# A change to a kernel

A Trainium2 kernel in raw Bass. Each change is traced through the code before it is run; then its result is given, and at the end why.

## The inputs

From the reference program:

~~~python
D_MODEL = 1024
BATCH = 1
SEQ = 256
DEPTH = 2
CTX_LEN = 256
GRID_W = 64
HEAD_DIM = 64
ROPE_THETA = 10000.0
EPS = 1e-6
NEG_INF = -1e30
D_FF = 2816
N_BRANCH = 4
BRANCH_W = 256
WA_Q_HEADS = 4
WA_KV_HEADS = 2
WA_WINDOW = 128
WA_BLOCK = 128
NA_HEADS = 4
NA_ROWS = 8
NA_COLS = 16
NA_QCOLS = 16
NA_KCOLS = 32
GA_Q_HEADS = 4
GA_KV_HEADS = 2
GA_BLOCK = 128
SSM_HEADS = 4
SSM_HEAD_DIM = 64
SSM_GROUPS = 2
SSM_STATE = 128
SSM_CONV = 5
SSM_CHUNK = 128
SSM_INNER = SSM_HEADS * SSM_HEAD_DIM
SSM_CONV_CH = SSM_INNER + 2 * SSM_GROUPS * SSM_STATE
IN_SIZES = (WA_Q_HEADS * HEAD_DIM, WA_KV_HEADS * HEAD_DIM, WA_KV_HEADS * HEAD_DIM,
            NA_HEADS * HEAD_DIM, NA_HEADS * HEAD_DIM, NA_HEADS * HEAD_DIM,
            GA_Q_HEADS * HEAD_DIM, GA_KV_HEADS * HEAD_DIM, GA_KV_HEADS * HEAD_DIM,
            SSM_INNER, SSM_CONV_CH, 2 * SSM_HEADS,
            N_BRANCH * D_MODEL)
kernel_name = 'hybrid_flow_backbone'
~~~

The reference program's inputs, by name, type and shape:

~~~text
x: float32 [1, 256, 1024]
c: float32 [1, 1024]
ctx: float32 [1, 256, 1024]
c_ctx: float32 [1024]
w_mod: float32 [2, 1024, 9216]
b_mod: float32 [2, 9216]
norm_ffn1: float32 [2, 1024]
ffn1_w_gate: float32 [2, 1024, 2816]
ffn1_w_up: float32 [2, 1024, 2816]
ffn1_w_down: float32 [2, 2816, 1024]
norm_mix: float32 [2, 1024]
w_in: float32 [2, 1024, 6920]
b_gate: float32 [2, 4096]
attn_sink: float32 [2, 4]
na_rpb: float32 [2, 4, 15, 31]
qk_norm_q: float32 [2, 64]
qk_norm_k: float32 [2, 64]
ssm_conv_w: float32 [2, 5, 768]
ssm_conv_b: float32 [2, 768]
ssm_dt_bias: float32 [2, 2, 4]
ssm_a_log: float32 [2, 2, 4]
ssm_d: float32 [2, 4]
ssm_norm: float32 [2, 256]
w_branch: float32 [2, 4, 256, 1024]
w_out: float32 [2, 1024, 1024]
norm_ffn2: float32 [2, 1024]
ffn2_w_gate: float32 [2, 1024, 2816]
ffn2_w_up: float32 [2, 1024, 2816]
ffn2_w_down: float32 [2, 2816, 1024]
final_norm: float32 [1024]
~~~

## The kernel

This version passes the check below. Parts that the changes do not touch are left out, as marked.

~~~python
from contextlib import ExitStack
import math
import numpy as np
import concourse.bass as bass
from concourse import mybir
F32 = mybir.dt.float32
F32R = mybir.dt.float32r
ALU = mybir.AluOpType
ACT = mybir.ActivationFunctionType
AX_X = mybir.AxisListType.X
P = 128
LAYERS = 2
D = 1024
DC = D // P
LAT, CTX = 256, 256
TOK = LAT + CTX
FF = 2816
HD = 64
# ... lines 19 to 46 left out
CONST_COLS = {}
# ... lines 48 to 58 left out
        lo, hi = CONST_COLS[name]
# ... lines 60 to 87 left out
    pos = np.arange(LAT)
# ... lines 89 to 96 left out
class Signal:
# ... lines 98 to 100 left out
    def done(self, ins, step=None):
        ins.then_inc(self.sem, self.by)
        self.count += self.by
        self.values[self.name, step] = self.count
    def mark(self, step):
        self.values[self.name, step] = self.count
    def wait(self, eng, step):
        eng.wait_ge(self.sem, self.values.get((self.name, step), self.by))
class Unit:
    def __init__(self, kind, rows, dmas, wide=False):
        self.kind, self.rows, self.dmas, self.wide = kind, rows, dmas, wide
SLOTS = 4
SLOT_ROWS = 8
PARTS = [(0, 8), (8, 6), (14, 8)]
MOD_FIRST = 16
AHEAD = 3
STORED = 3 * DC
EARLY = STORED + AHEAD
# ... lines 119 to 124 left out
PORTIONS = {(0, "in"): (0, 2 * DC, (0,), ()), (0, "gate"): (2 * DC, 3 * DC, (), (0,)), (0, "rest"): (3 * DC, 9 * DC, (1, 2), (1, 2)),
            (1, "in"): (0, 5 * DC, (0, 1), (0,)), (1, "rest"): (5 * DC, 9 * DC, (2,), (1, 2))}
def portion_group(l, portion):
    return [g for g, at in enumerate(MAC_GROUPS) if at[0] == l and at[1] < PORTIONS[l, portion][1]][-1]
HALVED = [(0, (1, 2)), (0, "out"), (0, (2, 2)), (1, (1, 2))]
def sweep_halves(l, name):
# ... lines 131 to 136 stand in the diff
    units, first = [], {}
    def stage(name, n, kind, rows, dmas=1):
        first[name] = len(units)
        units.extend(Unit(kind, rows, dmas) for _ in range(n))
# ... lines 141 to 143 left out
        for ffn in (1, 2):
# ... lines 145 to 162 left out
    for u, unit in enumerate(units):
        unit.slot = u % SLOTS
        count[unit.slot] += 16 * unit.dmas
        unit.loaded = count[unit.slot]
        unit.product = products
        products += unit.kind == "product"
    return units, first
def build(nc, values, x, c, ctx_tokens, c_ctx, w_mod, b_mod, norm_ffn1, ffn1_w_gate, ffn1_w_up, ffn1_w_down,
# ... lines 171 to 173 left out
    units, first = plan_units()
    product_units = [u for u, unit in enumerate(units) if unit.kind == "product"]
    quads = [units[first[at]].product for l in range(LAYERS) for at in (("up", l, 1, 0), ("in", l)) + ((("up", l, 2, 0),) if l + 1 < LAYERS else ())]
    w_slot, w_before, w_next, w_last, turn = [], [], {}, {}, 0
# ... lines 178 to 186 left out
        w_next[n] = n + 2 if not place else n + 4 if place[0] < 2 else None
    ffn_weights = {1: (ffn1_w_gate, ffn1_w_up, ffn1_w_down), 2: (ffn2_w_gate, ffn2_w_up, ffn2_w_down)}
    with ExitStack() as ctx:
        def sb(name, shape, dt=F32, where=ctx):
            return where.enter_context(nc.sbuf_tensor(name, shape, dt))
        def signal(name, by=1):
            return Signal(nc, ctx, name, values, by)
        X = sb("X", [P, DC, TOK])
        h_hi = sb("h_hi", [P, DC, TOK], F32R)
        h_lo = sb("h_lo", [P, DC, TOK], F32R)
        raw = [sb(f"raw{s}", [P, SLOT_ROWS, P]) for s in range(SLOTS)]
        w_hi = [sb(f"w_hi{s}", [P, SLOT_ROWS, P], F32R) for s in range(2)]
        w_lo = [sb(f"w_lo{s}", [P, SLOT_ROWS, P], F32R) for s in range(2)]
# ... lines 200 to 209 left out
        wa = sb("wa", [P, 2, TOK])
        wb = sb("wb", [P, 2, TOK])
# ... lines 212 to 235 left out
        with ExitStack() as region:
            inner_hi = sb("inner_hi", [P, 8, TOK], F32R, region)
            inner_lo = sb("inner_lo", [P, 8, TOK], F32R, region)
# ... lines 239 to 245 left out
        with ExitStack() as region:
            Q = sb("Q", [P, 8, TOK], F32, region)
# ... lines 248 to 265 left out
        bank = [ctx.enter_context(nc.psum_tensor(f"bank{b}", [P, TOK], F32)) for b in range(8)]
        def const(name):
            lo, hi = CONST_COLS[name]
# ... lines 269 to 272 left out
        unit_done = ctx.enter_context(nc.semaphore("unit_done"))
        hi_made = ctx.enter_context(nc.semaphore("hi_made"))
        lo_made = ctx.enter_context(nc.semaphore("lo_made"))
        hi_used = ctx.enter_context(nc.semaphore("hi_used"))
        silu_done = ctx.enter_context(nc.semaphore("silu_done"))
# ... lines 278 to 283 stand in the diff
        mac_dve = signal("mac_dve")
        mac_pool = signal("mac_pool")
# ... lines 286 to 322 left out
        h_hi_made = signal("h_hi_made")
# ... lines 324 to 346 left out
        gate_open = signal("gate_open")
# ... lines 348 to 351 left out
        merged = signal("merged")
        merged_last = signal("merged_last")
        merged_lo = signal("merged_lo")
# ... lines 355 to 358 left out
        ssm_read = signal("ssm_read")
# ... lines 360 to 379 left out
        def source_turn(last_layer, step):
            return (0, 1, 2, 3, 5, 6, 7, 8)[step] if last_layer else 2 * step
# ... lines 382 to 386 left out
        def gates_at(last_layer, t):
            per = 2 if last_layer else 1
            return range(min(max(per * t, 0), EARLY), min(max(per * (t + 1), 0), EARLY))
# ... lines 390 to 396 left out
        def mixer_turns(last_layer):
            return -(-EARLY // (2 if last_layer else 1))
        spreads = (wa, spread_odd)
        def gate_slot(d, k):
            if d % 4 == 0:
                return nbias[:, k, :, :].rearrange("p t c -> p (t c)")
# ... lines 403 to 414 stand in the diff
            return (h // 2 * HD, P + h * HD, 3 * P + h // 2 * HD)[br]
        def dve_link(dve, ins):
# ... lines 417 to 424 left out
        def in_tokens(l, c):
            return tokens(l, "q") if c in QCHUNKS or c >= SC_ else TOK
# ... lines 427 to 459 left out
        def token_units(l, part):
            rows = PARTS[part][1]
# ... lines 462 to 479 left out
        mac_after, sum_after, copy_after, turn_after, mac_slot = {}, {}, {}, {}, {}
        for (l, ffn), groups in MAC_PHASES.items():
            u0 = first["up", l, ffn, 0]
            pace = (first["down", l, ffn, 2] - u0) / len(groups)
            for i, g in enumerate(groups):
                for h in range(DC // 2):
                    mac_slot[g, h] = (i * (DC // 2) + h) % 3
                    mac_after.setdefault(u0 + int(pace * (i + h / (DC // 2))), []).append((g, h))
# ... lines 488 to 494 stand in the diff
                v = w[l].rearrange("(c p) n -> p c n", p=P)
                if rows is not None:
                    v = v[:, row0:row0 + rows, :]
                return v[:, :, bass.ds(col, P)]
            def load(u, i, per, *sources):
                unit = units[u]
                if u >= SLOTS or not isinstance(i, int):
                    old = units[u - SLOTS + per[0]]
                    if old.kind == "mod":
                        sp.wait_ge(unit_done, u - SLOTS + 1 + i * per[0])
                    else:
                        sp.wait_ge(lo_made, old.product - per[1] + 1 + i * per[1])
                for rows, src in sources:
                    sp.dma_start(raw[unit.slot][:, rows[0]:rows[1], :], src).then_inc(loaded[unit.slot], 16)
# ... lines 509 to 520 left out
            for l in range(LAYERS):
                if l == 0:
                    for j in range(MOD_FIRST):
                        unit = units[first["mod"] + j]
                        if j >= SLOTS:
                            sp.wait_ge(unit_done, j - SLOTS + 1)
                        sp.dma_start(raw[unit.slot][:, :, :].rearrange("p r c -> p (r c)").rearrange("p (k n) -> p k n", k=2),
                                     w_mod[0].rearrange("(k p) n -> p k n", p=P)[:, 2 * (j % 4):2 * (j % 4) + 2, j // 4 * 4 * P:(j // 4 + 1) * 4 * P]
                                     ).then_inc(loaded[unit.slot], 16)
                for ffn in (1, 2):
# ... lines 531 to 545 left out
                    for part, (c0, n) in enumerate(PARTS):
# ... lines 547 to 553 left out
                        if by_tokens(l, (ffn, part)):
                            for u, half, a in token_units(l, part):
                                unit = units[u]
# ... lines 557 to 568 left out
        def split_hi(act, n):
            if n is None or n >= len(product_units):
                return
            unit, before = units[product_units[n]], w_before[n]
            act.wait_ge(loaded[unit.slot], unit.loaded)
            if before is not None:
                act.wait_ge(hi_used, before + 1)
                act.wait_ge(lo_made, before + 1)
            act.activation(w_hi[w_slot[n]][:, 0:unit.rows, :], raw[unit.slot][:, 0:unit.rows, :], ACT.Copy).then_inc(hi_made, 1)
        def split_lo(dve, n):
            if n is None or n >= len(product_units):
                return
            unit, before = units[product_units[n]], w_before[n]
            dve.wait_ge(hi_made, n + 1)
            if before is not None:
                dve.wait_ge(unit_done, product_units[before] + 1)
            dve.tensor_tensor(w_lo[w_slot[n]][:, 0:unit.rows, :], raw[unit.slot][:, 0:unit.rows, :],
                              w_hi[w_slot[n]][:, 0:unit.rows, :].bitcast(F32), ALU.subtract).then_inc(lo_made, 1)
# ... lines 587 to 592 left out
                body(n_turns - 1)
        def at(u0, j, i):
# ... lines 595 to 617 stand in the diff
                pe.wait_ge(hi_made, unit.product + 1)
                for k in range(DC):
                    pe.matmul(psum, w_hi[s][:, k, :], h_hi[:, k, 0:n], start=(k == 0), stop=False)
                    mm = pe.matmul(psum, w_hi[s][:, k, :], h_lo[:, k, 0:n], start=False, stop=False)
                mm.then_inc(hi_used, 1)
            def lo_pass(u, psum, n):
                unit = units[u]
                s = w_slot[unit.product]
                pe.wait_ge(lo_made, unit.product + 1)
                for k in range(DC):
# ... lines 628 to 634 stand in the diff
            def branch_product(l, d, n):
                u = first["branch", l, d]
                unit = units[u]
                s = w_slot[unit.product]
                pe.wait_ge(hi_made, unit.product + 1)
                pe.wait_ge(lo_made, unit.product + 1)
                if d > 0 and d != 6:
                    merging.wait(pe, (l, d - 1 if d < 7 else 5, 3))
                for k in range(4):
                    psum = branch_bank(d, k)[:, 0:n]
# ... lines 645 to 650 left out
                    if k == 3:
                        mm.then_inc(hi_used, 1)
# ... lines 653 to 656 left out
                mm.then_inc(unit_done, 1)
            def first_pair(a, b, n, key):
                pe.wait_ge(lo_made, units[a].product + 1)
                for st in streams(n):
                    pair_pass((a, b), st, st == streams(n)[-1], (bank[0], bank[1]), 2 if st == streams(n)[-1] else 4, key)
            def first_quad(u0, n, key):
                for st in streams(n):
                    last = st == streams(n)[-1]
                    if key == (0, 1) and st == 0:
                        pe.wait_ge(lo_made, units[u0].product + 1)
# ... lines 667 to 672 left out
            def pair_pass(pair, st, last, banks, behind, key):
                cols = stream_cols(st)
# ... lines 675 to 697 left out
            def h_rhs(n):
                return lambda k: (h_hi[:, k, 0:n], h_lo[:, k, 0:n])
# ... lines 700 to 755 left out
            def up(l, ffn, part, n):
                u0, c0 = first["up", l, ffn, part], inner_first[l, ffn, part]
                for i in range(PARTS[part][1] // 2):
                    start = 0
                    if part == 0 and i == 0:
                        for j in range(2):
                            pe.wait_ge(silu_done if j == 0 else inner_made, c0)
# ... lines 763 to 767 left out
                    for j in range(start, 4):
                        if by_tokens(l, (ffn, part)) and (part, i, j) == (0, 0, 3):
                            pe.wait_ge(res_copied, 1)
# ... lines 771 to 777 stand in the diff
                key, n = next_norm(l, name)
                if key and (l, name) in HALVED and d == DC:
                    sum_squares(key, 0)
                if key and (l, name) not in HALVED and d == DC - 1:
# ... lines 782 to 789 left out
            def down_by_tokens(l, part):
                rows = PARTS[part][1]
                last_part = part == len(PARTS) - 1
                before = inner_first[l, 2, part]
                if part == 0:
                    pe.wait_ge(res_copied, len(RES_BANKS))
                for u, half, a in token_units(l, part):
                    s = w_slot[units[u].product]
                    wide_hi, wide_lo = (w[s][:, :, :].rearrange("p r c -> p (r c)").rearrange("p (k n) -> p k n", k=2) for w in (w_hi, w_lo))
                    pe.wait_ge(hi_made, units[u].product + 1)
                    last = last_part and a == rows // 2 - 1
                    def hi_terms(t):
                        for k in range(2):
                            c = 2 * a + k
                            if half == 0 and t == 0:
                                pe.wait_ge(inner_lo_made, before + c + 1)
# ... lines 806 to 815 left out
                    if last:
                        pe.wait_ge(lo_made, units[u].product + 1)
                        hi_terms(0)
                        tokens_done.done(lo_terms(0), (0, half))
                        hi_terms(1).then_inc(hi_used, 1)
                        mm = lo_terms(1)
                    else:
                        hi_terms(0)
                        hi_terms(1).then_inc(hi_used, 1)
                        pe.wait_ge(lo_made, units[u].product + 1)
                        lo_terms(0)
                        mm = lo_terms(1)
                    mm.then_inc(unit_done, 1)
            def down(l, ffn, part, n):
                if by_tokens(l, (ffn, part)):
                    return down_by_tokens(l, part)
                u0, a0 = first["down", l, ffn, part], add_first[l, (ffn, part)]
                rows = PARTS[part][1]
                last = inner_first[l, ffn, part] + rows
                for d in range(sweep_steps(l, (ffn, part))):
# ... lines 836 to 843 stand in the diff
            def prepare(l, step, i):
                if step == "qk":
                    n = in_tokens(l, NORMED[i])
# ... lines 847 to 915 left out
            for l in range(LAYERS):
# ... lines 917 to 943 left out
                for pos, c in enumerate(IN_ORDER):
                    if pos >= 4:
                        projected.wait(pe, (l, IN_ORDER[pos - 4]))
                    if pos == 0:
                        const_loads.wait(pe, "all")
# ... lines 949 to 955 stand in the diff
                n_tasks = len(tasks)
                n = tokens(l, "q")
                def score(t):
                    br, i, st, qt = tasks[t]
                    keys = slice(0, TOK) if st == 0 else slice(LAT, TOK)
                    for hh in range(2):
                        if t >= 1:
                            exped.wait(pe, (l, t - 1, hh))
                        rows = slice(HD * hh, HD * hh + HD)
# ... lines 965 to 982 left out
                def mix(job):
                    br, i, st, _ = tasks[2 * job]
# ... lines 985 to 1000 left out
                def state_output(step, g, s):
                    if step == 4:
                        ssm_read.wait(pe, (l, "y", 0))
# ... lines 1004 to 1015 left out
                for t in range(mixer_turns(last_layer)):
                    if 1 <= t <= n_tasks:
                        turn(t - 1)
                    if t < n_tasks:
# ... lines 1020 to 1027 stand in the diff
                            found = source_at(last_layer, t - 1)
                            if found:
                                state_output(*found)
# ... lines 1031 to 1033 left out
                            if t == last_source + 4:
                                for g in range(2):
# ... lines 1036 to 1042 stand in the diff
                        gate_open.wait(pe, (l, STORED + j - 1))
                        hi_pass(first["gate", l, j], bank[6][:, 0:n], n)
                        lo_pass(first["gate", l, j], bank[6][:, 0:n], n)
                    if d == 6:
                        gate_open.wait(pe, (l, STORED + DC - 1))
                    branch_product(l, d, n)
                u0, a0 = first["out", l], add_first[l, "out"]
                for d in range(sweep_steps(l, "out")):
                    pe.wait_ge(added, a0 + d - 1)
                    cols = stream_cols(d // DC) if (l, "out") in HALVED else slice(0, n)
                    if d == 0:
# ... lines 1054 to 1061 stand in the diff
                n = tokens(l, "ffn2")
                for part in range(len(PARTS)):
# ... lines 1064 to 1066 left out
        def _(act):
# ... lines 1068 to 1094 left out
            def up(l, ffn, part, n):
                u0, c0 = first["up", l, ffn, part], inner_first[l, ffn, part]
                n0 = units[u0].product
                def body(i):
                    straight = isinstance(i, int)
                    for j in range(4):
                        _, ii, per = at(u0, j, i)
                        c = c0 + j // 2
                        split_hi(act, w_next[n0 + 4 * i + j])
                        if j % 2 == 0:
                            act.wait_ge(unit_done, u0 + j + 1 + i * 4)
                            if not (straight and c + 2 * i < 2):
# ... lines 1107 to 1114 stand in the diff
                            copy_residual(4 * i + j - 1)
                        copy_rows(u0 + 4 * i + j)
                for i in range(PARTS[part][1] // 2):
                    body(i)
            def copy_rows(u):
                for g in copy_after.get(u, ()):
# ... lines 1121 to 1124 left out
                    act.activation(mac_rows[g % 2][:, 0:n], bank[6][:, 0:n], ACT.Copy).then_inc(mac_rows_copied, 1)
            def copy_residual(at_bank):
                t, half, b = RES_BANKS[at_bank]
                res_turned.wait(act, b)
                act.activation(res[:, t, half_cols(half)], bank[b][:, :], ACT.Copy).then_inc(res_copied, 1)
# ... lines 1130 to 1166 left out
            def copy_modulation(i):
                act.wait_ge(unit_done, first["mod"] + 4 * i + 4)
                if i >= 2:
                    act.wait_ge(mod_turned, i - 1)
                act.activation(scores[:, i % 2, :], row_bank(i)[:, :], ACT.Copy).then_inc(mod_copied, 1)
            def block_splits(l, name, u0):
                key, n = next_norm(l, name)
                halved = (l, name) in HALVED
# ... lines 1175 to 1184 stand in the diff
                                split_hi(act, n)
                        if halved and d == DC:
                            norm_root(key, 0)
                        if halved and d >= DC:
# ... lines 1189 to 1243 left out
            for l in range(LAYERS):
# ... lines 1245 to 1304 left out
                def open_gate(idx, written, psum):
                    k, d = idx // DC, idx % DC
                    act.wait_ge(unit_done, written + 1)
                    if idx < STORED:
                        if idx >= 2:
                            gates_stored[idx % 2].wait(act, (l, idx - 2))
                        dst = gstage[:, idx % 2, :]
                    else:
                        if d == 2:
                            gates_stored[0].wait(act, (l, STORED - 2))
                        if d == 3:
                            gates_stored[1].wait(act, (l, STORED - 1))
                        if d >= 4:
                            merged.wait(act, (l, d - 4))
                        dst = last_gate(d)
                    gate_open.done(act.activation(dst[:, 0:n], psum, ACT.Tanh, scale=0.5,
                                                  bias=vec1[:, l, V_BGATE + idx:V_BGATE + idx + 1]), (l, idx))
# ... lines 1322 to 1359 left out
                def store_y(job):
                    br, i, st, _ = tasks[2 * job]
# ... lines 1362 to 1374 left out
                n0 = units[first["gates", l]].product
                last_source = source_turn(last_layer, 7)
# ... lines 1377 to 1383 stand in the diff
                        exponents(t)
                    now = gates_at(last_layer, t)
# ... lines 1386 to 1399 left out
                    if t == root_turn(last_layer) and last_layer:
                        ssm_root()
# ... lines 1402 to 1408 stand in the diff
                        act.wait_ge(unit_done, first["gate", l, DC - 1] + 1)
                    h_hi_made.done(act.activation(h_hi[:, k, 0:n], Q[:, k, 0:n], ACT.Copy), (l, "merged", k))
                def split_merged_last(st):
                    k, cols = DC - 1, stream_cols(st)
                    merged_last.wait(act, (l, st))
                    h_hi_made.done(act.activation(h_hi[:, k, cols], Q[:, k, cols], ACT.Copy), (l, "merged", k, st))
                for d in range(DC):
                    j = d + AHEAD
                    if j < DC:
                        split_hi(act, w_next[units[first["gate", l, j]].product])
                        open_gate(STORED + j, first["gate", l, j], bank[6][:, 0:n])
# ... lines 1420 to 1426 stand in the diff
                n = tokens(l, "ffn2")
                if last_layer:
# ... lines 1429 to 1438 left out
        def _(dve):
            def link(ins):
                dve_link(dve, ins)
            def split_h(key, n, source, k):
                h_hi_made.wait(dve, (*key, k))
                h_made.done(dve.tensor_tensor(h_lo[:, k, 0:n], source, h_hi[:, k, 0:n].bitcast(F32), ALU.subtract), (*key, k))
# ... lines 1445 to 1455 left out
            def norm_scale(key, k, st):
                if k >= 2:
                    h_hi_made.wait(dve, (*key, k - 2, st))
# ... lines 1459 to 1461 left out
            def norm_lo(key, k, st):
                normed.wait(dve, (*key, k, st))
                h_hi_made.wait(dve, (*key, k, st))
# ... lines 1465 to 1478 left out
            def up(l, ffn, part, n):
                u0, c0 = first["up", l, ffn, part], inner_first[l, ffn, part]
                n0 = units[u0].product
                def body(i):
                    straight = isinstance(i, int)
                    for j in range(4):
                        _, ii, per = at(u0, j, i)
                        c = c0 + j // 2
                        b = (j // 2) % 2
                        split_lo(dve, w_next[n0 + 4 * i + j])
                        if j % 2 == 1:
                            dve.wait_ge(unit_done, u0 + j + 1 + i * 4)
# ... lines 1491 to 1502 stand in the diff
                    if (l, ffn, part, i) == (0, 1, 0, 3):
                        modulation_vectors(0, "gate")
            def multiply_add(u):
                for g, h in mac_after.get(u, ()):
# ... lines 1507 to 1512 left out
                    for k in (2 * h, 2 * h + 1):
# ... lines 1514 to 1516 left out
                        else:
                            mac_dve.wait(dve, (g, k - 1))
                            ins = dve.scalar_tensor_tensor(out=acc, in0=row, scalar=cact[:, k, 0:1], in1=acc, op0=ALU.mult, op1=ALU.add)
                        mac_dve.done(ins, (g, k))
            def add_block(l, name, u0, n, gate_i):
                key, _ = next_norm(l, name)
# ... lines 1523 to 1529 stand in the diff
                    dve.wait_ge(unit_done, u0 + d + 1)
                    for st in [d // DC] if halved else streams(n):
                        ins = dve.scalar_tensor_tensor(out=X[:, d % DC, stream_cols(st)], in0=bank[4 + d % 2][:, stream_cols(st)],
# ... lines 1533 to 1539 stand in the diff
                    if halved and d >= DC:
                        norm_scale(key, d - DC, 0)
# ... lines 1542 to 1548 left out
            def add_tokens(t, half):
# ... lines 1550 to 1554 left out
                else:
                    dve.wait_ge(unit_done, token_units(LAYERS - 1, 2)[4 * half + 3][0] + 1)
# ... lines 1557 to 1562 left out
            def finish_tokens(t):
# ... lines 1564 to 1569 left out
                dve.tensor_scalar(res[:, t, half_cols(1)], scaled[1][:, t, :], ssq[:, t, 3:4], None, ALU.mult).then_inc(dves_finished, 1)
# ... lines 1571 to 1671 left out
            for l in range(LAYERS):
# ... lines 1673 to 1810 left out
                def merge_last(st):
                    d, cols = DC - 1, stream_cols(st)
                    if st == 0:
                        add_last(2, slice(0, nq))
                        dve.wait_ge(unit_done, first["branch", l, d] + 1)
# ... lines 1816 to 1818 left out
                for d in range(DC):
# ... lines 1820 to 1822 left out
                    gate_open.wait(dve, (l, STORED + d))
                    for k in range(4 if d < DC - 1 else 3):
# ... lines 1825 to 1827 left out
                        else:
                            dve.wait_ge(unit_done, first["branch", l, d] + 1)
                        if d == DC - 1 and k == 2:
                            add_last(1, slice(0, nq))
                        to = Q[:, d, 0:nq] if k == 0 else gate
                        merging.done(dve.scalar_tensor_tensor(out=to, in0=gate, scalar=1.0, in1=branch_bank(d, k)[:, 0:nq],
# ... lines 1834 to 1851 stand in the diff
                    norm_block((l, 2), range(1))
                else:
# ... lines 1854 to 1861 left out
        def _(pool):
# ... lines 1863 to 1932 left out
            def mixer_transfers(l):
# ... lines 1934 to 1948 left out
                def add_branches(d):
                    for k in range(1, 4):
                        merging.wait(pool, (l, d, k))
                        gate = (gate_slot(d, k) if k < 3 else last_gate(d))[:, 0:n]
                        ins = pool.tensor_tensor(Q[:, d, 0:n], Q[:, d, 0:n], gate, ALU.add)
                        if k < 3:
# ... lines 1955 to 1960 stand in the diff
                        decayed.wait(pool, (l, 7))
                        spread_rows(1)
                    gate_open.wait(pool, (l, idx))
# ... lines 1964 to 1974 left out
                        gates_loaded[d % 4].done(pool.dma_start(gate_slot(d, k)[:, 0:n], gate_rows[l, k * DC + d, :, 0:n]), (l, d))
                for d in range(4):
# ... lines 1977 to 1989 stand in the diff
                    squares.wait(pool, (key, 0, st))
                    for k in range(1, DC - 1):
# ... lines 1992 to 1994 left out
                        before = wa[:, 0, stream_cols(st)] if k == 1 else wb[:, 1, stream_cols(st)]
# ... lines 1996 to 2021 left out
def kernel(**inputs):
# ... lines 2023 to 2029 left out
    for _ in range(2):
        nc = _bacc.Bacc("TRN2", target_bir_lowering=False, num_devices=1)
        args = [nc.dram_tensor(n, a.shape, _mybir.dt.from_np(a.dtype), kind="ExternalInput").ap() for n, a in arrays.items()]
        for i, (shape, dtype) in enumerate(_OUTS):
            args.append(nc.dram_tensor(f"out_{i}_dram", shape, _mybir.dt.from_np(_np.dtype(dtype)), kind="ExternalOutput").ap())
# ... lines 2035 to 2037 left out
~~~

## The check

Each version is built for the chip and then run in the instruction-level simulator with its race detector on. The run must end, and the outputs must be finite and agree with the reference within bounds. A version can fail by a data race, a semaphore race, a deadlock, NaN or inf, wrong values, a read of memory that it has not written, or a refusal by the build. The simulator fills memory that was never written with NaN and refuses most reads of bytes that still belong to an earlier tile.

## Change 1, to the kernel above

~~~diff
--- before.py
+++ after.py
@@ -131,6 +131,8 @@
     return 2 if (l, name) in HALVED else 1
 def by_tokens(l, name):
     return l == LAYERS - 1 and name in [(2, part) for part in range(len(PARTS))]
+def ends_in_halves(l, ffn, part, j):
+    return (l, (ffn, part)) in HALVED and j == 2 * PARTS[part][1] - 1
 def sweep_steps(l, name):
     return PARTS[name[1]][1] if by_tokens(l, name) else DC * sweep_halves(l, name)
 def plan_units():
@@ -278,6 +280,9 @@
         inner_made = ctx.enter_context(nc.semaphore("inner_made"))
         inner_hi_made = ctx.enter_context(nc.semaphore("inner_hi_made"))
         inner_lo_made = ctx.enter_context(nc.semaphore("inner_lo_made"))
+        half_inner = signal("half_inner")
+        half_hi = signal("half_hi")
+        half_lo = signal("half_lo")
         added = ctx.enter_context(nc.semaphore("added"))
         mod_copied = ctx.enter_context(nc.semaphore("mod_copied"))
         wm_loaded = [signal(f"wm_loaded{s}", 16) for s in range(3)]
@@ -403,12 +408,17 @@
             return probs[:, k, :] if d % 4 == 1 else more_gates[:, 3 * (d % 4 - 2) + k, :]
         def last_gate(j):
             return (wa[:, 0, :], wa[:, 1, :], gstage[:, 0, :], gstage[:, 1, :])[j % 4]
-        def gate_bank(idx, n):
+        def late_gates(last_layer, t):
+            return source_turn(last_layer, 7) + 4 <= t < mixer_turns(last_layer)
+        def gate_bank(last_layer, idx, n):
+            t = idx // (2 if last_layer else 1)
             at = (idx % 2) * LAT if n == LAT else 0
-            return bank[6][:, at:at + n]
-        POOL_LOW = 3
+            return bank[7 if late_gates(last_layer, t) and t % 2 == 1 else 6][:, at:at + n]
+        POOL_LOW = (0, 1, 2, 4, 6)
         def halves_at(d):
-            return {4: range(0, 3), 5: range(3, 4), 6: range(4, 5), 7: range(5, 6)}.get(d, ())
+            return {4: (0, 1, 2), 5: (3,), 6: (4,), 7: (5, 6)}.get(d, ())
+        def lows_at(d):
+            return {5: (3,), 6: (5,)}.get(d, ())
         def branch_bank(d, k):
             return bank[(4, 5, 7, 6)[k]] if d == 6 else bank[k]
         def value_column(br, h):
@@ -488,7 +498,7 @@
                 at_unit = u0 + int(pace * (i + 1)) + 2
                 sum_after.setdefault(at_unit, []).append(g)
                 copy_after.setdefault(at_unit + 1, []).append(g)
-                turn_after.setdefault(at_unit + 2, []).append(g)
+                turn_after.setdefault(at_unit + 3, []).append(g)
         @block.sync
         def _(sp):
             def columns(w, l, col, rows=None, row0=0):
@@ -595,23 +605,34 @@
             return (u0 + 4 * i + j, 0, (0, 0)) if isinstance(i, int) else (u0 + j, i, (4, 4))
         @block.tensor
         def _(pe):
-            def product(u, i, per, *terms):
+            def product(u, i, per, psum, rows, rhs):
                 unit = units[u]
                 s = w_slot[unit.product]
                 pe.wait_ge(hi_made, unit.product + 1 + i * per[1])
-                for psum, row0, rows, rhs, before in terms:
-                    for k in range(rows):
-                        if before:
-                            before(k)
-                        hi, lo = rhs(k)
-                        pe.matmul(psum, w_hi[s][:, row0 + k, :], hi, start=(k == 0), stop=False)
-                        mm = pe.matmul(psum, w_hi[s][:, row0 + k, :], lo, start=False, stop=False)
+                for k in range(rows):
+                    hi, lo = rhs(k)
+                    pe.matmul(psum, w_hi[s][:, k, :], hi, start=(k == 0), stop=False)
+                    mm = pe.matmul(psum, w_hi[s][:, k, :], lo, start=False, stop=False)
                 mm.then_inc(hi_used, 1)
                 pe.wait_ge(lo_made, unit.product + 1 + i * per[1])
-                for psum, row0, rows, rhs, _ in terms:
-                    for k in range(rows):
-                        mm = pe.matmul(psum, w_lo[s][:, row0 + k, :], rhs(k)[0], start=False, stop=(k == rows - 1))
+                for k in range(rows):
+                    mm = pe.matmul(psum, w_lo[s][:, k, :], rhs(k)[0], start=False, stop=(k == rows - 1))
                 mm.then_inc(unit_done, 1)
+            def product_behind(u, psum, rows, rhs, ready):
+                unit = units[u]
+                s = w_slot[unit.product]
+                pe.wait_ge(hi_made, unit.product + 1)
+                for k in range(rows):
+                    if k == rows - 1:
+                        pe.wait_ge(lo_made, unit.product + 1)
+                        for j in range(rows - 1):
+                            pe.matmul(psum, w_lo[s][:, j, :], rhs(j)[0], start=False, stop=False)
+                    ready(k)
+                    hi, lo = rhs(k)
+                    pe.matmul(psum, w_hi[s][:, k, :], hi, start=(k == 0), stop=False)
+                    mm = pe.matmul(psum, w_hi[s][:, k, :], lo, start=False, stop=False)
+                mm.then_inc(hi_used, 1)
+                pe.matmul(psum, w_lo[s][:, rows - 1, :], rhs(rows - 1)[0], start=False, stop=True).then_inc(unit_done, 1)
             def hi_pass(u, psum, n):
                 unit = units[u]
                 s = w_slot[unit.product]
@@ -628,7 +649,7 @@
                     mm = pe.matmul(psum, w_lo[s][:, k, :], h_hi[:, k, 0:n], start=False, stop=(k == DC - 1))
                 mm.then_inc(unit_done, 1)
             def merged_low(l, k):
-                if k < POOL_LOW:
+                if k in POOL_LOW:
                     merged_lo.wait(pe, (l, k))
                 else:
                     h_made.wait(pe, (l, "merged", k) if k < DC - 1 else (l, "merged", k, 0))
@@ -771,7 +792,7 @@
                         if i > 0:
                             read = silu_done if j % 2 == 0 else inner_made
                             pe.wait_ge(read, i * 2 + (c0 + j // 2 - 1))
-                        product(*at(u0, j, i), (bank[j][:, 0:n], 0, DC, h_rhs(n), None))
+                        product(*at(u0, j, i), bank[j][:, 0:n], DC, h_rhs(n))
                         turn_macs(u0 + 4 * i + j)
                         sum_macs(u0 + 4 * i + j)
             def between(l, name, d):
@@ -836,8 +857,19 @@
                     if a0 + d >= 2:
                         pe.wait_ge(added, a0 + d - 1)
                     cols = stream_cols(d // DC) if (l, (ffn, part)) in HALVED else slice(0, n)
-                    product(u0 + d, 0, (0, 0), (bank[4 + d % 2][:, cols], 0, rows, lambda k: (inner_hi[:, k, cols], inner_lo[:, k, cols]),
-                                                (lambda k: pe.wait_ge(inner_lo_made, last - rows + k + 1)) if d == 0 else None))
+                    def inner_rhs(k):
+                        return inner_hi[:, k, cols], inner_lo[:, k, cols]
+                    def inner_ready(k):
+                        if k == rows - 1 and (l, (ffn, part)) in HALVED:
+                            half_lo.wait(pe, (l, ffn, part))
+                        else:
+                            pe.wait_ge(inner_lo_made, last - rows + k + 1)
+                    if d == DC:
+                        pe.wait_ge(inner_lo_made, last)
+                    if d == 0:
+                        product_behind(u0, bank[4][:, cols], rows, inner_rhs, inner_ready)
+                    else:
+                        product(u0 + d, 0, (0, 0), bank[4 + d % 2][:, cols], rows, inner_rhs)
                     turn_macs(u0 + d)
                     sum_macs(u0 + d)
                     between(l, (ffn, part), d)
@@ -949,7 +981,7 @@
                         pe.wait_ge(inner_made, inner_first[l, 1, 2] + PARTS[2][1])
                         first_quad(u0, TOK, (l, "mix"))
                     if pos >= 4:
-                        product(u0 + pos, 0, (0, 0), (bank[pos % 4][:, 0:in_tokens(l, c)], 0, DC, h_rhs(in_tokens(l, c)), None))
+                        product(u0 + pos, 0, (0, 0), bank[pos % 4][:, 0:in_tokens(l, c)], DC, h_rhs(in_tokens(l, c)))
                     for step, i in PREP.get(pos, ()):
                         prepare(l, step, i)
                 tasks = attention_tasks(last_layer)
@@ -1020,8 +1052,12 @@
                         score(t)
                     for j, idx in enumerate(gates_at(last_layer, t)):
                         if j == 0 and idx >= 1:
-                            gate_open.wait(pe, (l, idx - 1))
-                        hi_pass(first["gates", l] + idx, gate_bank(idx, n), n)
+                            if late_gates(last_layer, t):
+                                ssm_read.wait(pe, (l, "y", 1))
+                                gate_open.wait(pe, (l, gates_at(last_layer, t - 2)[-1]))
+                            else:
+                                gate_open.wait(pe, (l, idx - 1))
+                        hi_pass(first["gates", l] + idx, gate_bank(last_layer, idx, n), n)
                         if j == 0:
                             if t >= 2 and t % 2 == 0 and t // 2 <= n_tasks // 2:
                                 mix(t // 2 - 1)
@@ -1036,7 +1072,7 @@
                                     squares.wait(pe, (l, "ssm", g))
                                     mm = pe.matmul(bank[5][:, 0:n], const("ones"), wb[:, g, 0:n], start=(g == 0), stop=(g == 1))
                                 prep_done.done(mm, (l, "ssm"))
-                        lo_pass(first["gates", l] + idx, gate_bank(idx, n), n)
+                        lo_pass(first["gates", l] + idx, gate_bank(last_layer, idx, n), n)
                 for d in range(DC):
                     if d + AHEAD < DC:
                         j = d + AHEAD
@@ -1054,8 +1090,12 @@
                         merging.wait(pe, (l, 6, 3))
                     if (l, "out") in HALVED and d == DC:
                         h_made.wait(pe, (l, "merged", DC - 1, 1))
-                    product(u0 + d, 0, (0, 0), (bank[4 + d % 2][:, cols], 0, DC, lambda k: (h_hi[:, k, cols], h_lo[:, k, cols]),
-                                                (lambda k: merged_low(l, k)) if d == 0 else None))
+                    def merged_rhs(k):
+                        return h_hi[:, k, cols], h_lo[:, k, cols]
+                    if d == 0:
+                        product_behind(u0, bank[4][:, cols], DC, merged_rhs, lambda k: merged_low(l, k))
+                    else:
+                        product(u0 + d, 0, (0, 0), bank[4 + d % 2][:, cols], DC, merged_rhs)
                     between(l, "out", d)
                 if last_layer:
                     turn_residual(l)
@@ -1107,8 +1147,13 @@
                                 act.wait_ge(inner_made, i * 2 + (c - 1))
                             act.activation(wa[:, (j // 2) % 2, 0:n], bank[j][:, 0:n], ACT.Silu).then_inc(silu_done, 1)
                         if j % 2 == 1:
+                            cols = slice(0, n)
+                            if ends_in_halves(l, ffn, part, 4 * i + j):
+                                half_inner.wait(act, (l, ffn, part))
+                                half_hi.done(act.activation(inner_hi[:, 2 * i + 1, 0:LAT], wb[:, 1, 0:LAT], ACT.Copy), (l, ffn, part))
+                                cols = slice(LAT, n)
                             act.wait_ge(inner_made, i * 2 + (c + 1))
-                            act.activation(inner_hi[:, bass.ds(i * 2 + j // 2, 1), 0:n], wb[:, (j // 2) % 2:(j // 2) % 2 + 1, 0:n],
+                            act.activation(inner_hi[:, bass.ds(i * 2 + j // 2, 1), cols], wb[:, (j // 2) % 2:(j // 2) % 2 + 1, cols],
                                            ACT.Copy).then_inc(inner_hi_made, 1)
                         scale_rows(u0 + 4 * i + j)
                         if by_tokens(l, (ffn, part)) and part == 0 and 1 <= 4 * i + j <= 4:
@@ -1175,10 +1220,14 @@
                 for d in range(sweep_steps(l, name)):
                     if key and d == 0:
                         act.activation(early_root[:, n_roots[key]:n_roots[key] + 1], eps_col[:, 0:1], ACT.Sqrt)
-                    split_hi(act, w_next[units[u0 + d].product])
+                    narrow_end = key and not halved and d == DC - 1
+                    if not narrow_end:
+                        split_hi(act, w_next[units[u0 + d].product])
                     if key:
                         act.wait_ge(added, add_first[l, name] + d + 1)
                         square(key, d % DC, d // DC)
+                        if narrow_end:
+                            split_hi(act, w_next[units[u0 + d].product])
                         if halved and d == sweep_steps(l, name) - 1:
                             n = units[u0 + d].product + 3
                             if n - 2 in quads:
@@ -1377,7 +1426,7 @@
                 last_turn = mixer_turns(last_layer) - 1
                 for t in range(last_turn + 1):
                     for idx in gates_at(last_layer, t - 1):
-                        open_gate(idx, first["gates", l] + gates_at(last_layer, t - 1)[-1], gate_bank(idx, n))
+                        open_gate(idx, first["gates", l] + gates_at(last_layer, t - 1)[-1], gate_bank(last_layer, idx, n))
                     if 1 <= t <= n_tasks:
                         copy_turned(t - 1)
                     if t < n_tasks:
@@ -1402,7 +1451,7 @@
                     for idx in now[1:]:
                         split_hi(act, w_next[n0 + idx])
                 for idx in gates_at(last_layer, last_turn):
-                    open_gate(idx, first["gates", l] + EARLY - 1, gate_bank(idx, n))
+                    open_gate(idx, first["gates", l] + EARLY - 1, gate_bank(last_layer, idx, n))
                 def split_merged(k):
                     merged.wait(act, (l, k))
                     if k == 0:
@@ -1420,7 +1469,6 @@
                     for k in halves_at(d):
                         split_merged(k)
                     split_hi(act, w_next[units[first["branch", l, d]].product])
-                split_merged(DC - 2)
                 for st in streams(n):
                     split_merged_last(st)
                 block_splits(l, "out", first["out", l])
@@ -1491,12 +1539,20 @@
                             dve.wait_ge(silu_done, i * 2 + (c + 1))
                             if not (straight and c + 2 * i < 2):
                                 dve.wait_ge(inner_lo_made, i * 2 + (c - 1))
-                            dve.tensor_tensor(wb[:, b, 0:n], bank[j][:, 0:n], wa[:, b, 0:n], ALU.mult).then_inc(inner_made, 1)
+                            cols = slice(0, n)
+                            if ends_in_halves(l, ffn, part, 4 * i + j):
+                                half_inner.done(dve.tensor_tensor(wb[:, 1, 0:LAT], bank[3][:, 0:LAT], wa[:, 1, 0:LAT], ALU.mult), (l, ffn, part))
+                                cols = slice(LAT, n)
+                            dve.tensor_tensor(wb[:, b, cols], bank[j][:, cols], wa[:, b, cols], ALU.mult).then_inc(inner_made, 1)
+                            if ends_in_halves(l, ffn, part, 4 * i + j):
+                                half_hi.wait(dve, (l, ffn, part))
+                                half_lo.done(dve.tensor_tensor(inner_lo[:, 2 * i + 1, 0:LAT], wb[:, 1, 0:LAT],
+                                                               inner_hi[:, 2 * i + 1, 0:LAT].bitcast(F32), ALU.subtract), (l, ffn, part))
                         if j % 2 == 1:
                             dve.wait_ge(inner_hi_made, i * 2 + (c + 1))
                             at_chunk = bass.ds(i * 2 + j // 2, 1)
-                            dve.tensor_tensor(inner_lo[:, at_chunk, 0:n], wb[:, b:b + 1, 0:n],
-                                              inner_hi[:, at_chunk, 0:n].bitcast(F32), ALU.subtract).then_inc(inner_lo_made, 1)
+                            dve.tensor_tensor(inner_lo[:, at_chunk, cols], wb[:, b:b + 1, cols],
+                                              inner_hi[:, at_chunk, cols].bitcast(F32), ALU.subtract).then_inc(inner_lo_made, 1)
                         multiply_add(u0 + 4 * i + j)
                 for i in range(PARTS[part][1] // 2):
                     body(i)
@@ -1523,7 +1579,8 @@
                 halved = (l, name) in HALVED
                 for d in range(sweep_steps(l, name)):
                     late = halved and DC < d < sweep_steps(l, name) - 1
-                    if not halved:
+                    narrow_end = key and not halved and d == DC - 1
+                    if not halved and not narrow_end:
                         split_lo(dve, w_next[units[u0 + d].product])
                     for args in next_modulation(l, name, d):
                         modulation_vectors(*args)
@@ -1533,7 +1590,7 @@
                                                        scalar=gatev[:, gate_i, d % DC, st:st + 1],
                                                        in1=X[:, d % DC, stream_cols(st)], op0=ALU.mult, op1=ALU.add)
                     ins.then_inc(added, 1)
-                    if halved and not late:
+                    if halved and not late or narrow_end:
                         split_lo(dve, w_next[units[u0 + d].product])
                     if halved and d == DC:
                         norm_invert(key, 0)
@@ -1834,18 +1891,19 @@
                                                               op0=ALU.add, op1=ALU.mult), (l, d, k))
                     if d < DC - 1:
                         split_lo(dve, w_next[units[first["branch", l, d]].product])
-                    for k in halves_at(d):
-                        if k >= POOL_LOW:
-                            split_h((l, "merged"), nq, Q[:, k, 0:nq], k)
-                split_h((l, "merged"), nq, Q[:, DC - 2, 0:nq], DC - 2)
+                    for k in lows_at(d):
+                        split_h((l, "merged"), nq, Q[:, k, 0:nq], k)
                 for st in streams(nq):
                     merge_last(st)
-                split_lo(dve, w_next[units[first["branch", l, DC - 1]].product])
                 for st in streams(nq):
+                    if st == 1:
+                        split_lo(dve, w_next[units[first["branch", l, DC - 1]].product])
                     cols = stream_cols(st)
                     h_hi_made.wait(dve, (l, "merged", DC - 1, st))
                     h_made.done(dve.tensor_tensor(h_lo[:, DC - 1, cols], Q[:, DC - 1, cols], h_hi[:, DC - 1, cols].bitcast(F32), ALU.subtract),
                                 (l, "merged", DC - 1, st))
+                if nq == LAT:
+                    split_lo(dve, w_next[units[first["branch", l, DC - 1]].product])
                 add_block(l, "out", first["out", l], nq, 1)
                 n = tokens(l, "ffn2")
                 if last_layer:
@@ -1955,6 +2013,9 @@
                             pool_chain.done(ins, (l, d, k, "merge"))
                             pool_chain.wait(pool, (l, d, k, "merge"))
                     merged.done(ins, (l, d))
+                def split_low(k):
+                    h_hi_made.wait(pool, (l, "merged", k))
+                    merged_lo.done(pool.tensor_tensor(h_lo[:, k, 0:n], Q[:, k, 0:n], h_hi[:, k, 0:n].bitcast(F32), ALU.subtract), (l, k))
                 spread_rows(0)
                 for idx in range(STORED):
                     if idx == 6:
@@ -1977,13 +2038,15 @@
                     load_gates(d)
                 for d in range(DC - 1):
                     if d == 4:
-                        for k in range(POOL_LOW):
-                            h_hi_made.wait(pool, (l, "merged", k))
-                            merged_lo.done(pool.tensor_tensor(h_lo[:, k, 0:n], Q[:, k, 0:n], h_hi[:, k, 0:n].bitcast(F32), ALU.subtract), (l, k))
+                        for k in (0, 1, 2):
+                            split_low(k)
+                    if d == 6:
+                        split_low(4)
                     add_branches(d)
                     if d + 4 < DC:
                         merged.wait(pool, (l, d))
                         load_gates(d + 4)
+                split_low(6)
             def add_squares(l, name):
                 key, n = next_norm(l, name)
                 for st in streams(n):
~~~

### Trace

1. The hunks in order.
 - `ends_in_halves`, and the signals `half_inner`, `half_hi`, `half_lo`.
 - `late_gates` and `gate_bank`: some gate products move from bank 6 to bank 7.
 - `POOL_LOW` becomes a tuple; `halves_at` changes and `lows_at` is new.
 - `turn_after` moves one unit later.
 - `product` loses its terms; `product_behind` runs most low terms before the last row arrives.
 - `merged_low` tests membership; `down` at `d == 0` uses `product_behind` and `half_lo`.
 - The mixer on PE has new waits for late turns; `out` at `d == 0` uses `product_behind`.
 - ACT and DVE `up` split the last inner row by column halves (`wb`, `inner_hi`, `inner_lo`).
 - `block_splits` and `add_block` move a split at `narrow_end`.
 - ACT opens gates through the new `gate_bank`; `split_merged(DC - 2)` moves into the loop.
 - DVE and Pool share the merged low parts anew through `lows_at` and `split_low`.

2. Column halves. HALVED names part 2 only among the downs, with 8 rows, so the special unit is 15: i=3, j=3, b=1. DVE has waited for unit_done, silu_done and the earlier inner_lo_made before it writes `wb[:, 1, 0:LAT]` from `bank[3]`. ACT waits `half_inner` and writes `inner_hi[:, 7, 0:LAT]`. DVE then writes columns 256 up and increments inner_made, waits `half_hi`, and writes `inner_lo[:, 7, 0:LAT]`. The other half follows inner_made and inner_hi_made. Every byte of row 7 is written once, in two disjoint halves. Earlier PE readers of row 7 are products before up unit 15, and its unit_done covers them, because the Trainium skill's TensorE page says matmuls start and complete in program order. Does each engine wait for the other in a circle? The chain is DVE, ACT, DVE, so no.

3. Down's readers. At d=0, `inner_ready(7)` waits `half_lo` and reads columns 0:256 only. d=1 to 7 stay in that half; d=8 waits `inner_lo_made, last`. For k<7 the inner_lo_made counts are last-7 to last-1. Unhalved parts wait last for the final row. That closes.

4. `product_behind`. With rows=8 it gives the high and mixed terms for k=0..6, waits lo_made, gives low terms j=0..6, then k=7's high, mixed and low terms. `start` is only on k=0, and each row gets three terms. hi_used follows the last read of w_hi, and unit_done rides on the last low term. For the lo_made wait before `ready(7)`: down unit 0 is split by DVE at up unit 14 under the ordinary `n + 2`, before the last inner row. For out 0 it is split after branch 6. No cycle there.

5. Merged splits. ACT: d=4 rows 0,1,2; d=5 row 3; d=6 row 4; d=7 rows 5,6; then row 7. Pool lows: 0,1,2 before `add_branches(4)`, 4 before `add_branches(6)`, 6 at the end. DVE: 3 at d=5, 5 at d=6. Can DVE at d=6 hang on row 5, which ACT makes only at d=7? ACT's d=6 ends with the split of out 0, which needs branch 6's hi_used and lo_made. PE's branch 6 does not wait for DVE's d=6, and its lo_made came at DVE's d=4. ACT then takes row 5, whose merge Pool made at d=5. Row 6 needs DVE's d=6 merges, which precede `split_h`. Pool's wait for row 4 needs only ACT d=6. `merged_low` assigns 0,1,2,4,6 to `merged_lo`, and 3,5,7 to `h_made`. All eight rows have one writer and a matching wait.

6. `narrow_end` moves ACT's split after square and DVE's after added; PE's product d=7 does not need the split of a later weight. At one stream, the guarded `split_lo` still occurs once: in the loop for st==1, or after it for nq==LAT. The turn shift falls on a unit where `turn_macs` is called; its counterpart modulation waits are in left-out lines.

7. Late gates, layer 0. `source_turn(False, 7)` is 14, so late begins at t=18; mixer_turns is 27. One gate per turn. Banks: t=16 bank 6, t=17 bank 6 (not late, although odd), t=18 bank 6 (even), t=19 bank 7, t=20 bank 6. For late turns PE waits `gate_open.wait(pe, (l, gates_at(last_layer, t - 2)[-1]))`. At t=20 this names gate 18, the last user of bank 6, correct. At t=19 bank 7 is freed by `ssm_read (l, "y", 1)`. At t=18 it names gate 16. Who waits for gate 17, which lies in the same bank 6, columns 0:512?

8. Before, `gate_open.wait(pe, (l, idx - 1))` named gate 17. Now ACT's `open_gate(17)` runs at the start of ACT turn 18, reading bank 6 after unit_done of gate 17. PE in turn 18 runs `turn(17)`, `score(18)` and `hi_pass` for gate 18 with `start=True` on the same bank. `score(18)` waits `exped` of 17, made in ACT turn 17, before gate 17's tanh. gate_open for 16 also belongs to ACT turn 17. Neither orders PE behind the tanh of gate 17.

9. Does `ssm_read (l, "y", 1)` cover it? Its increment stands in left-out lines. `state_output` step 7 is issued in PE turn 15, and the squares from y are waited for in turn 18 itself, after this hi_pass. It would cover the tanh only if issued by ACT after the start of ACT turn 18, or by an engine waiting on it; nothing printed shows that.

10. Layer 1: source_turn is 8, late begins at 12, mixer_turns 14. t=11 holds gates 22,23 in bank 6 at 0 and 256; t=12 holds 24,25 in the same places and waits gate 21 (`gates_at(10)[-1]`). The same hole recurs. The PSUM page of the Trainium skill states that a TensorE write and a ScalarE read of one bank and quadrant at once collide. In the d loop, `gate_open` of `STORED + j - 1` covers all earlier gates, since ACT increments in order.

11. Weighing: the inner halves, the merged splits and `product_behind` close. The bank alternation is right from the second late turn on, but at its first turn two consecutive gates both use bank 6 and the wait names the gate before them. The forecast is unordered access to bank 6 between ACT's read and PE's write, subject to the left-out `ssm_read` line.

Verdict before the run: it fails with a data race (chance of passing: 30 in 100).

### Result

The version failed with a data race.

~~~text
PsumBankConflict: PSUM bank conflict (core 0): Activation READ(bank6) and the earlier PE WRITE(bank6) both use PSUM bank 6, partitions 0-31, and nothing orders them: the earlier instruction is PE instruction #3414 and engine Activation is only synchronized with PE instructions through #3396.
Prior Instruction I-5339 :  PE Matmult out=[dt.float32@bank6_set:[[512, 128], [1, 512]]] in=[dt.float32r@h_lo_set+1536:[[4096, 128], [1, 512]], dt.float32r@w_hi0_set+384:[[1024, 128], [1, 128]]] start_tensor_calc=False stop_tensor_calc=False tile_size=(128, 128) tile_position=(0, 0) 
Current Instruction I-16505 : ACT Activation wait:S[gates_stored1]>=128 out=[dt.float32@gstage_set+512:[[1024, 128], [1, 512]]] in=[dt.float32@bank6_set:[[512, 128], [1, 512]], dt.float32@vec1_set+113:[[256, 128], [1, 1]], 0.5, 0] func=ActivationFunctionType.Tanh  update:S[gate_open]++1
~~~

## Trying a fix

Steps 7 and 8 found this fault. The Activation READ, a Tanh into `gstage` slot 1, is likely gate 17; PE #3414, row 3 of `h_lo`, is gate 18's `hi_pass`. The first late turn must wait for `idx - 1`; later ones alternate banks.

~~~diff
--- before.py
+++ after.py
@@ -1055,5 +1055,5 @@
                             if late_gates(last_layer, t):
                                 ssm_read.wait(pe, (l, "y", 1))
-                                gate_open.wait(pe, (l, gates_at(last_layer, t - 2)[-1]))
+                                gate_open.wait(pe, (l, gates_at(last_layer, t - 2)[-1] if late_gates(last_layer, t - 1) else idx - 1))
                             else:
                                 gate_open.wait(pe, (l, idx - 1))
~~~

Turn 18 of layer 0 now waits for gate 17, and turn 12 of layer 1 for gate 23, before writing bank 6. Turn 19 of layer 0 and turn 13 of layer 1 keep the wait two turns back. The added order existed before the change and closes no new cycle. The remaining risk is a fault hidden so far: a left-out user of bank 7 in late turns, or the moved splits. Chance of passing: 77 in 100.

The patched version passed the check.

The pass confirms the order at both first late turns, subject to what the simulator checks; the patched version was not run on a chip. The patch cures the fault. It gives up only the overlap of each first late turn with the Tanh of the turn before, that is of gate 18 with gate 17 in layer 0 and of gates 24 and 25 with gates 22 and 23 in layer 1, which a shared bank did not allow. Giving bank 7 to the even late turns in `gate_bank`, and bank 6 to the odd ones, looks like another mend and would keep that overlap. It was not run, and whether bank 7 is free at those turns rests on left-out lines. Neither the moved splits nor `turn_after` was tested alone.

## Why change 1 failed

The Trainium skill's PSUM page decides the case: accesses to a bank must be ordered by bank and quadrant, and a TensorE write meeting a ScalarE read there raises `PSUM_COLLISION`. Before the change, `gate_open.wait(pe, (l, idx - 1))` protected every gate turn from the second on. On a chip a colliding read mostly gets wrong data, and the new gate could overwrite the old one before it is read.

The trace in hindsight. The forecast was right, and steps 7 and 8 decided it. The wait `gates_stored1>=128` in the message fits gate 17 of layer 0: eight odd stores, through gate 15, at 16 each.

Step 9 rested on left-out lines, the increment of `ssm_read` and `source_at`; the result settles that this wait does not order the pair. Step 8's use of `score(18)` holds only if t is below `n_tasks`, which is not printed. Step 6 left the modulation shift open, and step 4's `n + 2` rests partly on left-out lines.

Step 10's second case, gates 22 and 23 against 24 and 25 at t=12, was not what the failing run reported. In the patched version t=12 waits for gate 23, because `late_gates(last_layer, t - 1)` is false there.

To carry over. When a change alternates PSUM banks, or any other buffers, and loosens the wait to the turn before last, check the first turn of the new scheme, where the turn before may still have used the same one.
